# A change to a kernel

A Trainium2 kernel in raw Bass. Each change is traced through the code before it is run; then its result is given, and at the end why.

## The inputs

From the reference program:

~~~python
D_MODEL = 1024
BATCH = 1
SEQ = 256
DEPTH = 2
CTX_LEN = 256
GRID_W = 64
N_MIXERS = 2
N_HEADS = 8
HEAD_DIM = 64
V_DIM = 2 * HEAD_DIM
QK_WIDTH = N_HEADS * 2 * HEAD_DIM
V_WIDTH = N_HEADS * V_DIM
ROPE_THETA = 10000.0
ROPE_PAIRS = HEAD_DIM // 4
N_FOURIER_GROUPS = 4
FOURIER_GROUP = D_MODEL // N_FOURIER_GROUPS
D_FF = 2816
N_MOD = 9
Q_BLOCK = 128
EPS = 1e-6
N_ATTN_LAYERS = (DEPTH + N_MIXERS - 1) // N_MIXERS
N_FOURIER_LAYERS = DEPTH // N_MIXERS
DEPTH_2 = 1
CHUNK = 64
SB_BLOCK = 128
SB_HEADS = 8
SB_HEAD_DIM = 64
SB_WIDTH = SB_HEADS * SB_HEAD_DIM
RET_HEADS = 8
RET_QK_DIM = 64
RET_V_DIM = 128
RET_QK_WIDTH = RET_HEADS * RET_QK_DIM
RET_V_WIDTH = RET_HEADS * RET_V_DIM
IN_COLS = 3 * SB_WIDTH + 2 * RET_QK_WIDTH + 2 * RET_V_WIDTH
N_BRANCHES = 2
ROPE_BASE = 10000.0
N_GROUPS = 4
EXPERTS_PER_GROUP = 4
N_EXPERTS = N_GROUPS * EXPERTS_PER_GROUP
TOP_K_IN_GROUP = 2
D_FF_EXPERT = 512
_drawn_inputs = setup_inputs
def setup_inputs(seed=0):
    out = dict(first_inputs(seed))
    for name, value in second_inputs(seed + 1).items():
        if name != "x":
            out[name + "_2"] = value
    return out
def setup_inputs(seed=0):
    import zlib
    import numpy as np
    out = dict(_drawn_inputs(seed))
    spreads = {}
    factors = {'attn_q_g': 3.68,
     'attn_k_g': 4.026,
     'attn_lam_q1': 3.816,
     'attn_lam_k1': 5.071,
     'attn_lam_q2': 3.929,
     'attn_lam_k2': 8.0,
     'norm_mix_g_2': 2.679,
     'b_gate_2': 6.304,
     'ret_norm_g_2': 5.062,
     'norm_ffn_g_2': 3.184,
     'b_group_router_2': 4.149,
     'b_expert_router_2': 4.061,
     'norm_final_g_2': 2.841}
    for name, (base, spread) in spreads.items():
        noise = np.random.default_rng([zlib.crc32(name.encode()), seed]).standard_normal(out[name].shape)
        drawn = base * np.exp(spread * noise) if base else spread * noise
        out[name] = __import__('jax').numpy.asarray(drawn.astype(out[name].dtype))
    for name, factor in factors.items():
        out[name] = (out[name] * factor).astype(out[name].dtype)
    return out
~~~

## The kernel

This version passes the check below. Parts that the changes do not touch are left out, as marked.

~~~python
from contextlib import ExitStack
import numpy as np
import concourse.bass as bass
from concourse import mybir
F32 = mybir.dt.float32
F32R = mybir.dt.float32r
ALU = mybir.AluOpType
ACT = mybir.ActivationFunctionType
AX_X = mybir.AxisListType.X
P = 128
D = 1024
KD = D // P
# ... lines 13 to 19 left out
U = 4
# ... lines 21 to 23 left out
MOD_W = 256
MOD_UNITS = N_MOD * D // MOD_W
MOD_NEED = 2 * D // MOD_W
MOD_FIRST = 3 * D // MOD_W
MOD_BOTH = 2 * D // MOD_W
MOD_LATE = 8
MOD_JOBS = 2 * MOD_UNITS - MOD_FIRST + MOD_BOTH - MOD_LATE
# ... lines 31 to 51 left out
N_GROUPS = 4
IN_GROUP = 4
ONE_BLOCK = 2
QUARTERED = 1
STEPS = 6
WIDE_USERS = 8 * P + 6
EXP_FF = 512
BIG = 1e30
# ... lines 60 to 65 stand in the diff
HALF_UP = UP_SLABS // 2
SMALL = 4
THIRD = 5
ROOT_MEAN = 1.0 / 32
assert ROOT_MEAN ** 2 * D == 1.0
QUART = 6
QUARTER = P // 4
HALF = P // 2
XG_SLOTS = 3 * P
# ... lines 75 to 118 left out
CONST = {}
# ... lines 120 to 122 left out
    CONST[_name] = (_at, _n)
# ... lines 124 to 136 left out
def make_constants():
    c = np.zeros((P, N_CONST), np.float32)
    def put(name, a):
        at, n = CONST[name]
# ... lines 141 to 150 left out
    before = (i[:, None] < i[None, :]).astype(np.float32)
    put("keep", np.concatenate([before, np.ones((P, P)), before], 1))
    put("first", np.tile(np.array([4.0, 3.0, 2.0, 1.0]), (P, 1)))
# ... lines 154 to 242 left out
def build(nc, t, out):
    ph = phases()
# ... lines 245 to 248 left out
    with ExitStack() as ctx:
        place = [-(-nc.sbuf_base // TURN) * TURN]
        def sb(name, width, dt=F32, parts=P, at=None):
            where = place[0] if at is None else at
            if at is None:
                place[0] += 32 * -(-width // 8)
                assert place[0] <= 229344 - 32, (name, place[0])
            return nc.alloc_sbuf_tensor_at(name, [parts, width], dt, offset=where)
# ... lines 257 to 260 left out
        SLOT = KD * P
# ... lines 262 to 266 left out
        xs_at = place[0]
# ... lines 268 to 278 left out
        cst_at = place[0]
# ... lines 280 to 329 left out
        A = At(region)
# ... lines 331 to 354 left out
        A = At(region)
        A.at = modw_at
# ... lines 357 to 364 left out
        A = At(region)
# ... lines 366 to 378 left out
        router_at = A.at - 4 * (KD * 20) - 96
        yr = sb("yr", HEADS * SEQ, at=region)
        ret_sq = sb("ret_sq", HEADS * SEQ, at=sq_at)
        A = At(region)
        uhi = A("uhi", 2 * D, F32R)
        ulo = A("ulo", 2 * D, F32R)
        xghi = A("xghi", KD * XG_SLOTS, F32R)
        xglo = A("xglo", KD * XG_SLOTS, F32R)
        xg_small = A("xg_small", KD * P)
# ... lines 388 to 393 left out
        order = A("order", N_GROUPS * IN_GROUP + 1, mybir.dt.int32)
# ... lines 395 to 397 left out
        x_tok = sb("x_tok", 2 * D, at=sq_at)
        pmat = sb("pmat", 2 * SLOTS, F32R, at=rv_at)
        sg_small = sb("sg_small", SEQ, at=rv_at + 4 * (2 * SLOTS))
        hf_small = sb("hf_small", SEQ, at=rv_at + 4 * (2 * SLOTS + SEQ))
# ... lines 402 to 404 left out
        hf_third = sb("hf_third", SEQ, at=rv_at + 4 * (2 * SLOTS + 2 * SEQ))
        assert 2 * SLOTS + 3 * SEQ <= 2 * BOTH + 2 * BOTH and 5 * SEQ <= 2 * SLOTS
# ... lines 407 to 413 stand in the diff
            return ps[parts, 512 * b + first:512 * b + first + n]
        rope_table = cst[:, CONST["cosA"][0]:CONST["cosA"][0] + 2 * SEQ]
        modps = bank(7).rearrange("p (b c) -> p b c", c=2)
        landed = [sem(f"landed{u}") for u in range(U)]
# ... lines 418 to 424 left out
        mod_landed = [sem(f"mod_landed{s}") for s in range(U)]
# ... lines 426 to 447 left out
            return 32 + 16 * TILES * (n // TILES + 1)
        ret_shifted = in_x[0:2]
# ... lines 450 to 456 stand in the diff
        csil_ready = sem("csil_ready")
        eps_ready = sem("eps_ready")
# ... lines 459 to 463 left out
        moe_hi = sem("moe_hi")
        moe_lo = sem("moe_lo")
        moe_used = sem("moe_used")
# ... lines 467 to 481 left out
        def tn2(name, n=0):
            return tn(name, 2 * n).rearrange("p (h n) -> p h n", h=2)
# ... lines 484 to 497 left out
        def lanes(t):
            return 3 if t < IN_GROUP else 2
# ... lines 500 to 507 left out
        def wide_in(t):
            if t >= IN_GROUP:
                return (2, 3)
            return (0,) if t == ONE_BLOCK else (0, 1)
# ... lines 512 to 517 left out
        def silu_through(t, b):
            order = (0, SMALL, THIRD, 1) if t == 0 else blocks_in(t)
# ... lines 520 to 528 left out
        def up_pair(t, c):
            return up_at(t) + c
        def down_pair(t, c):
            return up_at(t + 1) + (UP_SLABS if t + 1 < STEPS else 0) + c
        def down_third(t, c):
            return up_at(t + 1) + (UP_SLABS if t + 1 < IN_GROUP else 0) + c
        def pair_slab(i, lane):
            j = (2 * i + lane) % RAWS
            return (raw if j < U else raw_more)[:, j % U * SLOT:(j % U + 1) * SLOT]
        def picked_slab(i, picked):
            j = 2 * i % RAWS
            return (raw if j < U else raw_more)[:, bass.ds(j % U * SLOT + picked, SLOT)]
# ... lines 541 to 549 stand in the diff
                SPLIT.append((b, i))
                USED[b, i] = len(USED) + 1
        def used_narrow(b, first):
            for i in range(first, first + HALF_UP):
                USED[b, i] = len(USED) + 1
        for t_ in range(STEPS + 1):
            for first in ((0, HALF_UP) if t_ < STEPS else ()):
                early = t_ == first == 0
                for c_ in range(HALF_UP if early else 0):
# ... lines 559 to 569 left out
        split_no = {x: q for q, x in enumerate(SPLIT)}
        THIRD_USED = {i: n for (b_, i), n in USED.items() if b_ in (THIRD, QUART)}
        def parts_through(q):
            return q + (3 if q else 2)
        def due(used):
            return next((q for q in range(RING, len(SPLIT)) if USED[SPLIT[q - RING]] >= used), len(SPLIT))
        def due_in(t, used):
            return min(due(used), split_no[wide_in(t + 1)[0], up_pair(t + 1, 0)] if t + 1 < STEPS else len(SPLIT))
        def written(t, b, c):
# ... lines 579 to 592 stand in the diff
        Y_ORDER = (0, 1, 2)
        PLACES = {0: 0, 1: 1, 2: 2, 3: 2}
        WEIGHTS = {0: 0, 1: 1, 2: 2, 3: 2, SMALL: 5, THIRD: 6, QUART: 7}
# ... lines 596 to 625 left out
        def turned_pair(q):
            return bank(4 + q % 2).rearrange("p (k h f) -> p k h f", k=2, h=2)
        def token_pair(x, q):
            return x[:, :].rearrange("p (h k f) -> p k h f", h=2, k=KD)[:, 2 * q:2 * q + 2]
# ... lines 630 to 632 left out
        def col(name, k=0):
            at = VEC[name] + k
            return cols[:, at:at + 1]
# ... lines 636 to 737 left out
        S = {}
# ... lines 739 to 776 left out
        def _(sp):
            def mod_unit(l, m, dst, landed_):
                sp.dma_start(dst.rearrange("p (k n) -> p k n", k=KD), k128(t["w_mod"][l])[:, :, bass.ds(m * MOD_W, MOD_W)]).then_inc(landed_, 16)
            def slab(r, u, nk, src, first=False):
                if not first:
                    sp.wait_ge(lo_ready, U * (r - 1) + u + 1)
                sp.dma_start(raw[:, u * SLOT:u * SLOT + nk * P].rearrange("p (k n) -> p k n", k=nk), src).then_inc(landed[u], 16)
# ... lines 784 to 810 left out
            def shifts_ret(name):
                def before(c):
# ... lines 813 to 827 left out
            def mod_load(r, u, lowest, jobs=range(MOD_JOBS)):
# ... lines 829 to 843 left out
                if job < 2 * MOD_BOTH + U:
                    if slot % 2:
                        sp.wait_ge(mod_rows, 5)
                    else:
                        sp.wait_ge(mod_jobs, 2 * MOD_BOTH - 2 + slot)
# ... lines 849 to 853 left out
            def late_units(js):
                for j in js:
                    if j == 0:
                        sp.wait_ge(slab_done, U * ph["l0f1.down2"][0])
                    if j == 4:
                        sp.wait_ge(mod_jobs, MOD_JOBS)
# ... lines 860 to 969 left out
            sp.wait_ge(slab_done, U * (ph["wout"][0] + 2))
            experts = {}
            def expert_at(t_, lane, ready):
                rank, p = rank_of(t_, lane), turn_of(t_, lane)
                p += N_GROUPS * rank + (1 if rank else 0)
                sp.wait_ge(S["rt_order"], ready)
                experts[t_, lane] = sp.value_load(order[0:1, p:p + 1], min_val=0, max_val=N_GROUPS * IN_GROUP - 1)
            def expert_rows(w, t_, lane):
                return w[0].rearrange("e (k p) n -> p e k n", p=P)[:, bass.ds(experts[t_, lane], 1)]
            def pair_load(i, lane, src):
                before = i - U
                if before >= 0:
                    splits = [split_no[b, before] for b in range(4) if (b, before) in split_no and (b in (1, lane) or b == 2 + lane)]
                    if splits:
                        sp.wait_ge(moe_lo, parts_through(max(splits)))
                    if lane and (SMALL, before) in USED:
# ... lines 986 to 995 stand in the diff
                if t_ == lane == 0 and c < 2:
                    for j, half_landed in enumerate((pair_landed(c, 0)[0], landed[0] if c else S["in_dft"])):
                        sp.dma_start(pair_slab(c, 0)[:, j * 512:(j + 1) * 512], w[:, :, 2 * c + j:2 * c + j + 1].rearrange("p a k n -> p (a k n)")).then_inc(half_landed, 16)
                    return
                src = w[:, :, 2 * (c % 4):2 * (c % 4) + 2].rearrange("p a k n -> p (a k) n")
                third_load(up_pair(t_, c), src) if lane == 2 else pair_load(up_pair(t_, c), lane, src)
            def down_load(t_, c, lane):
# ... lines 1003 to 1023 stand in the diff
            sp.wait_ge(S["fin_out"], 1)
            sp.dma_start(out[0, 0:P, :], out_t[:, 0:D]).then_inc(out_done, 16)
            sp.wait_ge(out_done, 32)
        @block.scalar
        def _(act):
            link_at = [0]
            def link(ins):
                link_at[0] += 1
                ins.then_inc(act_link, 1)
                act.wait_ge(act_link, link_at[0])
            def split_hi(r, u, nk, wait_done=True, at=0):
                act.wait_ge(landed[u], 16 * r + 16)
                if wait_done:
                    act.wait_ge(slab_done, U * (r - 1) + u + 1)
                nc.scalar.activation(hi[:, u * PITCH + at:u * PITCH + at + nk * P], raw[:, u * SLOT:u * SLOT + nk * P], ACT.Copy).then_inc(hi_ready, 1)
# ... lines 1039 to 1069 left out
            def mod_scale(r, u, lowest):
                if U * lowest < 2 * MOD_BOTH:
                    return
                act.wait_ge(mod_landed[u], 16 * r + 16 * (1 - 2 * MOD_BOTH // U + (0 if u % 2 else MOD_BOTH // 2)))
# ... lines 1074 to 1077 left out
            def row_copy(batch):
# ... lines 1079 to 1084 left out
                nc.scalar.activation(row_buffer(batch), bank(BATCH_BANK[batch], MOD_W), ACT.Copy).then_inc(mod_rows_copied, 1)
            def hidden_pair(r, p, T, j, split0, split1, part=None):
# ... lines 1087 to 1090 left out
                nc.scalar.activation(chunk(hhi, j, part=part or tok(T)), hf[:, p * BOTH:p * BOTH + T], ACT.Copy).then_inc(hhi_ready, 1)
                split1()
            def late_hi(late, k):
                s, gain, set_ = late
                if s == FOURIER_NORM:
                    nc.scalar.activation(chunk(nhi, k, part=X_COLS), chunk(xs, k, part=X_COLS), ACT.Copy, scale=gain(k)).then_inc(S["xf_ready"], 1)
# ... lines 1097 to 1099 left out
                nc.scalar.activation(chunk(nhi, k, part=X_COLS), chunk(xs, k, part=X_COLS), ACT.Copy, scale=gain(k)).then_inc(nhi_ready, 1)
            def hidden_pair_late(r, p, h, j, split0, split1):
# ... lines 1102 to 1105 left out
                nc.scalar.activation(chunk(hhi, j, part=H_COLS), hf[:, p * BOTH:p * BOTH + SEQ], ACT.Copy).then_inc(hhi_ready, 1)
                split1()
            def finish_hi(s, k):
# ... lines 1109 to 1112 left out
                nc.scalar.activation(fin_rest(k), out.bitcast(F32), ACT.Identity, scale=-1.0, bias=shift).then_inc(nhi_ready, 1)
# ... lines 1114 to 1232 left out
            def q_square(h):
# ... lines 1234 to 1241 left out
                nc.scalar.activation(q_pair(h)[:, 0:SEQ], bank(h % U, SEQ), ACT.Copy, scale=col("q_g")).then_inc(evacuated, 1)
# ... lines 1243 to 1245 left out
            def q_root():
                act.wait_ge(S["qk_var"], 4)
                nc.scalar.activation(tq[:, BOTH:BOTH + 4 * HEADS], tr[:, BOTH:BOTH + 4 * HEADS], ACT.Sqrt, scale=1.0 / 64).then_inc(S["qk_rstd"], 1)
# ... lines 1249 to 1256 left out
            def keep_v(c, half):
# ... lines 1258 to 1262 left out
                nc.scalar.activation(dst, bank(half).rearrange("p (t n) -> p t n", t=2), ACT.Copy).then_inc(evacuated, 1)
# ... lines 1264 to 1267 left out
            def exps(n):
# ... lines 1269 to 1271 left out
                for c in range(2):
                    ti = 2 * (n % 2) + c
                    nc.scalar.activation(ee[:, ti * BOTH:(ti + 1) * BOTH], bank(4 + ti), ACT.Exp, bias=mx[:, ti:ti + 1],
                                         scale=q_scale(n)[:, c:c + 1], accum_out=rsum[:, ti:ti + 1]).then_inc(S["exp_done"], 1)
            def turned_copy(n):
# ... lines 1277 to 1281 left out
                nc.scalar.activation(dst, bank(weight_bank(n)).rearrange("p (k n) -> p k n", k=4), ACT.Copy).then_inc(S["at_copied"], 1)
# ... lines 1283 to 1289 left out
            def o_hi(h):
                act.wait_ge(S["on_turned"], h + 1)
                nc.scalar.activation(chunk(nhi, h, part=slice(0, SEQ)), bank(TURN_BANK[h % TILES], SEQ), ACT.Copy, scale=gqk[:, 0:1]).then_inc(S["on_hi"], 1)
# ... lines 1293 to 1332 left out
            for g in range(FOURIER_GROUPS):
                act.wait_ge(S["y_done"], 2 * g + 1)
                nc.scalar.activation(spectrum(yt_hi, g, 0), bank(SPEC_BANK[g][0], SPEC_W), ACT.Copy, scale=rstd[:, 0:1]).then_inc(S["y_copied"], 1)
                act.wait_ge(S["y_done"], 2 * g + 2)
                nc.scalar.activation(spectrum(yt_hi, g, 1), bank(SPEC_BANK[g][1], SPEC_W), ACT.Copy, scale=rstd[:, 1:2]).then_inc(S["y_copied"], 1)
            def freq_hi(g, n):
                act.wait_ge(S["f_done"], n)
                nc.scalar.activation(frequencies(hhi, g), bank(FREQ_BANK[g], SEQ + 1), ACT.Copy).then_inc(S["f_hi"], 1)
                act.wait_ge(S["f_hi"], 2 * g + 1)
                nc.scalar.activation(chunk(hhi, FOURIER_GROUPS + g, part=H_COLS)[0:P - 1], turned_tokens(hhi, g), ACT.Copy).then_inc(S["f_hi"], 1)
# ... lines 1343 to 1345 left out
            nc.scalar.activation(edge_hi[:, :], bank(EDGE_BANK, SEQ, 0, slice(0, FOURIER_GROUPS)), ACT.Copy).then_inc(S["y_copied"], 1)
# ... lines 1347 to 1352 left out
            def rows_hi(k):
                act.wait_ge(nt_ready, scaled_before(6) + k + 1)
                nc.scalar.activation(chunk(nhi, k, part=slice(0, SEQ)), nt[:, (k % 2) * BOTH:(k % 2) * BOTH + SEQ], ACT.Copy).then_inc(nhi_ready, 1)
# ... lines 1356 to 1358 left out
            def beside(T):
                for c in range(4):
                    if T == SBO_AT[c]:
                        act.wait_ge(S["sbo_done"], c + 1)
                        nc.scalar.activation(chunk(nhi, c, part=X_COLS), bank(6, SEQ), ACT.Copy).then_inc(S["sb_hi"], 1)
# ... lines 1364 to 1398 left out
            def ret_hi(h):
                act.wait_ge(S["mix_full"], h + 1)
                nc.scalar.activation(chunk(nhi, h, part=X_COLS), yr[:, h * SEQ:(h + 1) * SEQ], ACT.Copy).then_inc(S["ro_hi"], 1)
# ... lines 1402 to 1405 left out
            def mix_hi(c):
                act.wait_ge(S["gate_raw"], c + 1)
                nc.scalar.activation(chunk(nhi, c, part=slice(0, SEQ)), gates[:, c * SEQ:(c + 1) * SEQ], ACT.Copy).then_inc(S["mix_hi"], 1)
# ... lines 1409 to 1411 left out
            for q in range(4):
# ... lines 1413 to 1416 left out
                nc.scalar.activation(token_pair(uhi, q), turned_pair(q), ACT.Copy).then_inc(S["xt_hi"], 1)
            act.wait_ge(var_ready, 15)
            act.wait_ge(S["xt_sq"], 8)
            for h in range(2):
                root = nc.scalar.activation(tn("inv", 2)[:, h:h + 1], tn("ss", 8)[:, 6 + h:7 + h], ACT.Sqrt, bias=tn("mean", 2)[:, h:h + 1], scale=1.0 / D)
# ... lines 1422 to 1426 left out
            def gather_hi(k, first):
                act.wait_ge(S["g_ps"], (0 if first else KD) + k + 1)
# ... lines 1429 to 1436 stand in the diff
                    act.wait_ge(S["m_hidden"], blocks_before(t_))
                else:
                    act.wait_ge(S["ws_ready"], 2 if b > 3 else 1)
                at = 5 * WEIGHTS[b] + 4
                nc.scalar.activation(sg_of(b), gate_of(b), ACT.Silu, scale=wslot[:, at:at + 1]).then_inc(S["m_silu"], 1)
            def hidden_hi(t_, b):
                act.wait_ge(S["m_turned"], blocks_through(t_, third_in(t_) if b > 3 else b))
                turned = turned_of(b).rearrange("p (q n) -> p q n", q=4) if b == QUART else turned_of(b)
                nc.scalar.activation(mh_of(0, t_, b), turned, ACT.Copy).then_inc(S["mh_hi_done"], 1)
            def half_slab_hi(i, j):
                act.wait_ge(pair_landed(i, 0)[0], 48)
                if j:
                    act.wait_ge(landed[0], 16 * (ph["wout"][0] + 3)) if i else act.wait_ge(S["in_dft"], 64)
                at = slice(j * 512, (j + 1) * 512)
                nc.scalar.activation(ring(True, i)[:, at], pair_slab(i, 0)[:, at], ACT.Copy).then_inc(moe_hi, 1)
            def moe_split_hi(q, picked):
                b, i = SPLIT[q]
                for lane in ((0, 1) if b == 1 else (b // 3,)):
                    act.wait_ge(*pair_landed(i, lane))
                if q >= RING:
                    act.wait_ge(moe_used, USED[SPLIT[q - RING]])
                src = picked_slab(i, picked) if b == 1 else pair_slab(i, b // 3)
                nc.scalar.activation(ring(True, q), src, ACT.Copy).then_inc(moe_hi, 1)
            def y_hi(b):
                act.wait_ge(moe_used, USED[b, down_pair(IN_GROUP - 1, DOWN_SLABS - 1)])
                for n in range(2):
                    at = side(b) * D + n * 512
                    nc.scalar.activation(uhi[:, at:at + 512], bank(Y_BANK[b] + n), ACT.Copy).then_inc(S["yo_hi"], 1)
            act.wait_ge(S["rt_order"], 1)
            picked = act.value_load(order[0:1, 4:5], min_val=0, max_val=SLOT)
# ... lines 1467 to 1469 left out
            for i in range(1, 4):
                gather_hi(2 * i, True)
                gather_hi(2 * i + 1, True)
                if i == 1:
                    for j in range(2):
# ... lines 1475 to 1480 stand in the diff
            nc.scalar.activation(tn("e2", 2), tn("d", 2), ACT.Exp).then_inc(S["rt_e2"], 1)
            def moe_step(q):
# ... lines 1483 to 1485 left out
                for t_ in range(STEPS):
                    for b in blocks_in(t_):
                        if q == due_in(t_, written(t_, b, HALF_UP - 1)):
# ... lines 1489 to 1500 left out
            for n in range(2):
                act.wait_ge(moe_used, USED[2, down_pair(STEPS - 1, DOWN_SLABS - 1)] - 1 + n)
                nc.scalar.activation(uhi[:, n * 512:(n + 1) * 512], bank(Y_BANK[2] + n), ACT.Copy).then_inc(S["yo_hi"], 1)
# ... lines 1504 to 1512 left out
            nc.scalar.activation(out_t[:, D:2 * D], out_t[:, D:2 * D], ACT.Copy, scale=tn("rstd", 2)[:, 1:2]).then_inc(rstd_ready, 1)
# ... lines 1514 to 1516 left out
        def _(dve):
            link_at = [0]
            def link(ins):
                link_at[0] += 1
                ins.then_inc(dve_link, 1)
                dve.wait_ge(dve_link, link_at[0])
            v = nc.vector
            def split_lo(r, u, nk, at=0):
                dve.wait_ge(hi_ready, U * r + u + 1)
                s = slice(u * PITCH + at, u * PITCH + at + nk * P)
                v.tensor_tensor(lo[:, s], raw[:, u * SLOT:u * SLOT + nk * P], hi[:, s].bitcast(F32), ALU.subtract).then_inc(lo_ready, 1)
# ... lines 1528 to 1594 left out
            def mod_job(r, u):
# ... lines 1596 to 1598 left out
                if U * r < 2 * MOD_BOTH:
# ... lines 1600 to 1602 left out
                    dve.wait_ge(mod_landed[2 * p], 16 * r + 16)
# ... lines 1604 to 1622 left out
                dve.wait_ge(mod_scaled, job + (1 - 2 * MOD_BOTH))
# ... lines 1624 to 1627 left out
                dve.wait_ge(mod_link, rest * job + (rest + 2 * MOD_BOTH * (KD - 1 - rest)))
# ... lines 1629 to 1904 left out
            def keep_k(u, h):
                v.tensor_scalar(qk[:, h * QKW + SEQ:(h + 1) * QKW], bank(u), col("k_g"), None, ALU.mult).then_inc(S["k_copied"], 1)
# ... lines 1907 to 1913 left out
                link(v.tensor_tensor(kx, kx, const("cosA"), ALU.mult))
# ... lines 1915 to 2164 left out
            def ret_scale(h):
                y = yr[:, h * SEQ:(h + 1) * SEQ]
                dve.wait_ge(S["ro_spread"], h + 1)
                v.scalar_tensor_tensor(out=y, in0=y, scalar=col("ret_norm", h), in1=bank(4 + h % 4, SEQ), op0=ALU.mult, op1=ALU.mult).then_inc(S["ro_scaled"], 1)
# ... lines 2169 to 2208 left out
            g3 = cols[:, VEC["norm_ffn"]:VEC["norm_ffn"] + KD].unsqueeze(2).to_broadcast([P, KD, 20])
            v.tensor_tensor(w3, w3, g3, ALU.mult).then_inc(S["router_scaled"], 1)
            plain("retout", gated(KD), first=mix)
# ... lines 2212 to 2218 stand in the diff
                link(v.reduce_sum(tn("mean", 2), tn("ss", 8)[:, 0:6].rearrange("p (q h) -> p h q", h=2), AX_X))
                v.tensor_scalar(tn("mean", 2), tn("mean", 2), 1.0 / D, EPS, ALU.mult, ALU.add).then_inc(var_ready, 1)
            def pair_rows(c):
# ... lines 2222 to 2225 left out
            plain("wout", add_to_x(SEQ, lambda c: [1.0]), side=pair_rows)
# ... lines 2227 to 2280 left out
            v.scalar_tensor_tensor(out=key, in0=counts, scalar=8.0, in1=const("first"), op0=ALU.mult, op1=ALU.add)
# ... lines 2282 to 2296 left out
            v.tensor_copy(order[:, 0:5], tn("now", 5)).then_inc(S["rt_order"], 1)
# ... lines 2298 to 2318 left out
            def place_tokens(a, b, slot="slot"):
                for h in range(2):
                    v.tensor_scalar(pmat[:, h * SLOTS + a:h * SLOTS + b], slot_row("iota")[:, a:b], tn(slot)[:, h:h + 1], None,
                                    ALU.is_equal).then_inc(S["rt_place"], 1)
# ... lines 2323 to 2333 left out
            v.tensor_copy(order[:, 5:17], sg_small[:, 220:232]).then_inc(S["rt_order"], 1)
            def gather_lo(k, first):
                dve.wait_ge(S["g_hi"], (0 if first else KD) + k + 1)
# ... lines 2337 to 2343 stand in the diff
                dve.wait_ge(moe_hi, parts_through(q))
                src = picked_slab(i, picked) if b == 1 else pair_slab(i, b // 3)
                v.tensor_tensor(ring(False, q), src, ring(True, q).bitcast(F32), ALU.subtract).then_inc(moe_lo, 1)
            for i in range(4):
                for j in range(2):
                    gather_lo(2 * i + j, True)
                    if i == 0:
                        dve.wait_ge(moe_hi, j + 1)
# ... lines 2352 to 2355 left out
                if i == 1:
                    for j in range(2):
                        dve.wait_ge(moe_hi, 3 + j)
# ... lines 2359 to 2368 stand in the diff
            turned_by = sg_small[:, 0:32].rearrange("p (h j g) -> p h j g", h=2, j=4)
            chosen_rank, shifted = tn2("chosen_rank", 4), tn2("shifted", 4)
# ... lines 2371 to 2397 left out
            w5 = tn2("w5", 5)
            dve.wait_ge(S["rt_exp"], 2)
            dve.wait_ge(S["rt_e2"], 2)
            v.tensor_tensor(in_turn[:, 1], in_turn[:, 1], tn2("e2", 1).to_broadcast([P, 2, 4]), ALU.mult)
            link(v.scalar_tensor_tensor(out=tn("den", 2), in0=tn("e2", 2), scalar=1.0, in1=tn("sum", 2), op0=ALU.add, op1=ALU.mult))
            v.tensor_tensor(in_turn[:, 0], in_turn[:, 0], in_turn[:, 1], ALU.add)
            v.tensor_copy(w5[:, :, 4:5], tn2("rstd", 1))
            link(v.reciprocal(tn("g1", 2), tn("den", 2)))
            v.tensor_tensor(w5[:, :, 0:4], in_turn[:, 0], tn2("g1", 1).to_broadcast([P, 2, 4]), ALU.mult).then_inc(S["rt_weights"], 1)
# ... lines 2407 to 2413 stand in the diff
                own = tn("own_turns", 4)
                dve.wait_ge(S["ws_ready"], 1)
# ... lines 2416 to 2419 left out
                link(v.tensor_scalar(own, slot_row("four"), float(ONE_BLOCK), None, ALU.is_equal))
# ... lines 2421 to 2426 left out
                ins.then_inc(S["ws_ready"], 1)
            def unused_places():
                v.memset(mh_third[:, QUARTERED % 2 * SEQ:(QUARTERED % 2 + 1) * SEQ].rearrange("p (q n) -> p q n", q=4)[:, :, QUARTER:HALF], 0.0).then_inc(S["ws_ready"], 1)
            def hidden(t_, b):
                dve.wait_ge(moe_used, written(t_, b, UP_SLABS - 1))
# ... lines 2432 to 2444 left out
            def small_add(t_):
                dve.wait_ge(moe_used, USED[SMALL, down_pair(t_, DOWN_SLABS - 1)])
# ... lines 2447 to 2451 left out
            def third_add(t_):
                dve.wait_ge(moe_used, THIRD_USED[down_third(t_, DOWN_SLABS - 1)])
# ... lines 2454 to 2458 left out
            def x_add(h):
                dve.wait_ge(S["sc_done"], h + 1)
                x = x_tok[:, h * D:(h + 1) * D]
                v.tensor_tensor(x, x, ps[:, (4 + 2 * h) * 512:(6 + 2 * h) * 512], ALU.add).then_inc(S["x_added"], 1)
            def moe_step(q):
# ... lines 2464 to 2471 stand in the diff
                    for b in blocks_in(t_):
                        if q == due_in(t_, written(t_, b, UP_SLABS - 1)):
                            if t_ == 0 and b == SMALL:
# ... lines 2475 to 2481 stand in the diff
                    if t_ < IN_GROUP and q == due(THIRD_USED[down_third(t_, DOWN_SLABS - 1)]):
                        third_add(t_)
                for b in (0, 1):
                    if q == due(USED[b, down_pair(IN_GROUP - 1, DOWN_SLABS - 1)]):
                        y_lo(b)
                for h in range(2):
                    if q == due(USED[3, up_pair(STEPS - 1, (HALF_UP - 1, HALF_UP + 1)[h])] + 1):
# ... lines 2489 to 2494 left out
            def gain_row(n):
                at = slice(D + n * 512, D + (n + 1) * 512)
                v.tensor_tensor(out_t[:, at], x_tok[:, at], gfin[:, n * 512:(n + 1) * 512], ALU.mult).then_inc(S["x_added"], 1)
# ... lines 2498 to 2519 left out
        def _(pe):
# ... lines 2521 to 3141 left out
            def chunk_rows(k):
                if k == 0:
                    pe.wait_ge(S["router_scaled"], 1)
                pe.wait_ge(evacuated, U * ph["wout"][0] + k + 1)
                q = k // 2
                if k % 2 == 0 and q >= 2:
                    pe.wait_ge(S["xt_lo"], q - 1)
# ... lines 3149 to 3157 left out
            plain("wout", part=slice(0, SEQ), chunk_ready=lambda k: pe.wait_ge(S["mix_lo"], k + 1),
# ... lines 3159 to 3166 left out
            before, ones = const("keep", P), const("ones")
            pe.matmul(bank(1, 20), ones, sel[:, 0:20], start=True, stop=False)
            pe.matmul(bank(1, 20), ones, sel[:, 20:40], start=False, stop=True).then_inc(S["rt_counts"], 1)
            pe.matmul(bank(0, 40), before, sel, start=True, stop=False)
            pe.matmul(bank(0, 20, 20), ones, sel[:, 0:20], start=False, stop=True).then_inc(S["rt_counts"], 1)
# ... lines 3172 to 3178 stand in the diff
                    pe.wait_ge(S["g_lo"], max(KD + k - 3, KD))
                elif k >= 4:
                    pe.wait_ge(S["g_lo"], k - 3)
                for j, u in enumerate((uhi, ulo)):
                    for h in range(2):
                        ins = pe.matmul(o, u[:, h * D + k * P:h * D + (k + 1) * P], pmat[:, h * SLOTS + n0:h * SLOTS + n0 + n],
                                        start=(j == h == 0), stop=(j == h == 1))
# ... lines 3186 to 3192 stand in the diff
                ins.then_inc(S["sm_ps"], 1)
            def slab_split(b, i):
                q = split_no[b, i]
# ... lines 3196 to 3205 left out
            def up_first(c):
                h_, l_ = ring(True, c), ring(False, c)
                for j in range(2):
                    o, xh, xl, w, first, last = up_operands(0, c, j)
                    pe.wait_ge(moe_hi, 2 * c + j + 1)
                    pe.wait_ge(S["g_lo"], 2 * c + j + 1)
# ... lines 3212 to 3215 left out
                ins.then_inc(moe_used, 1)
            def up_wide(t_, c, b):
# ... lines 3218 to 3228 left out
                ins.then_inc(moe_used, 1)
            def up_narrow(t_, c, b):
# ... lines 3231 to 3250 left out
                ins.then_inc(moe_used, 1)
            def down_wide(t_, c, b):
# ... lines 3253 to 3260 left out
                ins.then_inc(moe_used, 1)
            def down_narrow(t_, c, b):
# ... lines 3263 to 3271 left out
                if b == QUART:
                    pe.wait_ge(S["ws_ready"], 3)
# ... lines 3274 to 3278 left out
                ins.then_inc(moe_used, 1)
# ... lines 3280 to 3289 left out
            def scatter_large(h):
                if h == 0:
                    pe.wait_ge(S["yo_lo"], 4)
                    pe.wait_ge(S["ys_added"], added(IN_GROUP - 1, THIRD))
# ... lines 3294 to 3299 left out
                ins.then_inc(S["sc_done"], 1)
            def slot_weight_sums(b):
# ... lines 3302 to 3308 stand in the diff
            pe.wait_ge(S["rt_place"], 2)
            for k in range(4):
                gather(k, True)
            pe.wait_ge(S["xt_lo"], 3)
            for c in range(4):
                if c:
                    pe.wait_ge(S["g_lo"], 2 * c + 2)
                up_first(c) if c < 2 else up_wide(0, c, 0)
# ... lines 3317 to 3335 stand in the diff
                for first in ((0, HALF_UP) if t_ else (HALF_UP,)):
                    for b in narrow_in(t_):
                        if t_ == 1 and first == 0 and b != SMALL:
                            for x in wide_in(0):
                                turn_hidden(0, x)
                        for c in range(first, first + HALF_UP):
                            up_narrow(t_, c, b)
# ... lines 3343 to 3349 stand in the diff
                            scatter_large((c - HALF_UP + 1) // 2)
                if t_ == 0:
                    continue
                if t_ == STEPS - 1:
                    pe.wait_ge(S["x_added"], 2)
                for b in narrow_in(t_ - 1):
                    if b != SMALL:
                        for x in wide_in(t_):
# ... lines 3358 to 3366 left out
            pe.wait_ge(S["mh_hi_done"], blocks_before(STEPS))
            pe.wait_ge(S["mh_lo_done"], lows_before(STEPS))
            for c in range(DOWN_SLABS):
                down_wide(STEPS - 1, c, 3)
            for n in range(2):
# ... lines 3372 to 3378 left out
                ins.then_inc(moe_used, DOWN_SLABS - 1 if n == 0 else 1)
# ... lines 3380 to 3406 left out
~~~

## The check

Each version is built for the chip and then run in the instruction-level simulator with its race detector on. The run must end, and the outputs must be finite and agree with the reference within bounds. A version can fail by a data race, a semaphore race, a deadlock, NaN or inf, wrong values, a read of memory that it has not written, or a refusal by the build. The simulator fills memory that was never written with NaN and refuses most reads of bytes that still belong to an earlier tile.

## Change 1, to the kernel above

~~~diff
--- before.py
+++ after.py
@@ -60,6 +60,8 @@
 SLOTS = 5 * P
 SLOTS_FIRST = 2 * P
 RAWS = 8
+SPARE = 3
+THIRD_RING = U + SPARE
 RING = 6
 UP_SLABS = 8
 DOWN_SLABS = 4
@@ -407,7 +409,10 @@
         y_small = sb("y_small", 512, at=cst_at + 4 * CONST["blk64"][0])
         mh_hi = sb("mh_hi", 2 * 1024, F32R, at=xs_at)
         mh_lo = sb("mh_lo", 2 * 1024, F32R, at=xs_at + 4 * 2 * 1024)
+        raw_early = sb("raw_early", 4 * SLOT, at=xs_at)
         raw_third = sb("raw_third", 4 * SLOT, at=region)
+        raw_spare = [sb(f"raw_spare{n}", SLOT, at=at) for n, at in enumerate((cst_at + 4 * CONST["cosA"][0], A.at, A.at + 4 * SLOT))]
+        assert A.at + 8 * SLOT <= router_at
         raw_more = sb("raw_more", U * SLOT, at=nhi_at)
         ps = ctx.enter_context(nc.psum_tensor("ps", [P, 8 * 512], F32))
         def bank(b, n=512, first=0, parts=slice(0, P)):
@@ -450,7 +455,6 @@
         def times_ret_shifted(j):
             return times_shifted(2 * HEADS - 1) + 2 * 16 * TILES * (j // 2 + 1)
         x_squared = sem("x_squared")
-        third_landed = landed
         in_vec = sem("in_vec")
         in_const = sem("in_const")
         cols_ready = sem("cols_ready")
@@ -541,9 +545,16 @@
         def pair_landed(i, lane):
             return slot_landed[(2 * i + lane) % RAWS], 16 * (2 * i // RAWS + 3)
         def third_slab(i):
-            return raw_third[:, i % U * SLOT:(i % U + 1) * SLOT]
+            if i < U:
+                return raw_early[:, i * SLOT:(i + 1) * SLOT]
+            j = (i - U) % THIRD_RING
+            return raw_third[:, (j - SPARE) * SLOT:(j - SPARE + 1) * SLOT] if j >= SPARE else raw_spare[j][:, :]
         def third_at(i):
-            return third_landed[i % U], 16 * (ph["wout"][0] + 2 + i // U + 1 + (0 if i % U else 1))
+            u, before = i % (2 * U), i // (2 * U)
+            if u < U:
+                return landed[u], 16 * (ph["wout"][0] + 2 + before + 1 + (0 if u else 1))
+            u -= U
+            return mod_landed[u], 16 * ((MOD_JOBS - 1 - u) // U + 1 - 2 * MOD_BOTH // U + (0 if u % 2 else MOD_BOTH // 2) + before + 1)
         SPLIT, USED = [], {}
         def used_wide(bs, i):
             for b in bs:
@@ -579,14 +590,18 @@
             return USED[third_in(t) if b > 3 else b, up_pair(t, c)]
         def added(t, b):
             return 2 * t + (1 if b == SMALL else 2)
+        def narrow_turn(t):
+            return HALF_UP + (1 if t == ONE_BLOCK else 0)
         def turned_at(t, b):
             if b >= SMALL:
-                return USED[wide_in(t)[-1], up_pair(t, HALF_UP)] + 1
+                return USED[wide_in(t)[-1], up_pair(t, narrow_turn(t))] + 1
             if t == STEPS - 1:
                 return USED[3, down_pair(t - 1, 0)] + 1
             return USED[SMALL, down_pair(t - 1, DOWN_SLABS - 1) if t else up_pair(1, HALF_UP - 1)] + 1
         def first_bank(k):
             return (6, 7, 2, 3)[k % 4]
+        def second_bank(k):
+            return (7, 2, 4, 5)[k % 4]
         GATE_BANK = {0: 0, 1: 1, 2: 0, 3: 1}
         UP_BANK = {0: 0, 1: 1, 2: 0, 3: 1}
         Y_BANK = {0: 4, 1: 6, 2: 4, 3: 4, SMALL: 2, THIRD: 3}
@@ -986,10 +1001,12 @@
                         sp.wait_ge(moe_used, USED[SMALL, before])
                 sp.dma_start(pair_slab(i, lane), src).then_inc(pair_landed(i, lane)[0], 16)
             def third_load(i, src):
-                if i < U:
+                if i == 0:
+                    sp.wait_ge(moe_hi, 4)
+                if i == U + SPARE:
                     sp.wait_ge(S["g_ps"], 2 * KD)
-                else:
-                    sp.wait_ge(moe_used, THIRD_USED[i - U])
+                if i >= 2 * U:
+                    sp.wait_ge(moe_used, THIRD_USED[i - (THIRD_RING if i >= U + THIRD_RING else 2 * U)])
                 sp.dma_start(third_slab(i), src).then_inc(third_at(i)[0], 16)
             def up_load(t_, c, lane):
                 w = expert_rows(t["w_exp_gate_2"] if c < 4 else t["w_exp_up_2"], t_, lane)
@@ -1003,21 +1020,36 @@
                 src = expert_rows(t["w_exp_down_2"], t_, lane)[:, :, c].rearrange("p a n -> p (a n)")
                 third_load(down_third(t_, c), src) if lane == 2 else pair_load(down_pair(t_, c), lane, src)
             TOGETHER = ((0, 0), (0, 1), (1, 0), (1, 1), (0, 2), (1, 2), (2, 0), (2, 1), (2, 2), (3, 2), (3, 1), (3, 0))
-            for lane in range(3):
+            thirds = [(t_ - d, c, d) for t_ in range(IN_GROUP + 1) for d in range(2) if 0 <= t_ - d < IN_GROUP for c in range(DOWN_SLABS if d else UP_SLABS)]
+            def next_thirds(n):
+                for t_, c, down in thirds[:n]:
+                    if c == down == 0:
+                        expert_at(t_, 2, 2)
+                    (down_load if down else up_load)(t_, c, 2)
+                del thirds[:n]
+            for lane in range(2):
                 expert_at(0, lane, 2 if lane else 1)
                 for c in range(HALF_UP):
                     up_load(0, c, lane)
-            for t_ in range(STEPS):
-                for first in ((0, HALF_UP) if t_ else (HALF_UP,)):
+            next_thirds(HALF_UP + SPARE + 2)
+            for lane in (1, 0):
+                for c in range(HALF_UP, UP_SLABS):
+                    up_load(0, c, lane)
+            next_thirds(2)
+            for t_ in range(1, STEPS):
+                for first in (0, HALF_UP):
                     for c, lane in TOGETHER:
-                        if lane < lanes(t_):
+                        if lane < 2:
                             if c == first == 0:
                                 expert_at(t_, lane, 2)
                             up_load(t_, first + c, lane)
-                if 0 < t_:
-                    for c, lane in TOGETHER:
-                        if lane < lanes(t_ - 1):
-                            down_load(t_ - 1, c, lane)
+                        elif t_ < IN_GROUP:
+                            next_thirds(1)
+                for c, lane in TOGETHER:
+                    if lane < 2:
+                        down_load(t_ - 1, c, lane)
+                    elif t_ <= IN_GROUP:
+                        next_thirds(1)
             for lane in (1, 0):
                 for c in range(DOWN_SLABS):
                     down_load(STEPS - 1, c, lane)
@@ -1429,8 +1461,8 @@
                 at = k * XG_SLOTS + (0 if first else SLOTS_FIRST)
                 n = SEQ if first else P
                 if not first:
-                    nc.scalar.activation(xg_small[:, k * P:(k + 1) * P], bank(4 + k % 4, P, P), ACT.Copy, scale=col("norm_ffn", k))
-                nc.scalar.activation(xghi[:, at:at + n], bank(first_bank(k) if first else 4 + k % 4, n), ACT.Copy, scale=col("norm_ffn", k)).then_inc(S["g_hi"], 1)
+                    nc.scalar.activation(xg_small[:, k * P:(k + 1) * P], bank(second_bank(k), P, P), ACT.Copy, scale=col("norm_ffn", k))
+                nc.scalar.activation(xghi[:, at:at + n], bank(first_bank(k) if first else second_bank(k), n), ACT.Copy, scale=col("norm_ffn", k)).then_inc(S["g_hi"], 1)
             def silu(t_, b):
                 act.wait_ge(moe_used, written(t_, b, HALF_UP - 1))
                 if t_:
@@ -1475,6 +1507,8 @@
                         half_slab_hi(1, j)
                 else:
                     moe_split_hi(i, None)
+                if i == 2:
+                    nc.scalar.activation(token_pair(x_tok, 3), turned_pair(3), ACT.Copy).then_inc(S["xt_hi"], 1)
             act.wait_ge(S["sm_ps"], 1)
             nc.scalar.activation(smat[:, :], ps[:, 4 * 512:4 * 512 + 5 * SEQ], ACT.Copy).then_inc(S["sm_done"], 1)
             act.wait_ge(S["rt_e2"], 1)
@@ -2212,7 +2246,8 @@
             mix_lo(KD - 1)
             def pair_lo(q):
                 dve.wait_ge(S["xt_hi"], q + 1)
-                v.tensor_copy(token_pair(x_tok, q), turned_pair(q))
+                if q < 3:
+                    v.tensor_copy(token_pair(x_tok, q), turned_pair(q))
                 v.tensor_tensor(token_pair(ulo, q), turned_pair(q), token_pair(uhi, q).bitcast(F32), ALU.subtract).then_inc(S["xt_lo"], 1)
             def early_mean():
                 dve.wait_ge(S["xt_sq"], 6)
@@ -2337,7 +2372,7 @@
                 at = k * XG_SLOTS + (0 if first else SLOTS_FIRST)
                 n = SEQ if first else P
                 at = slice(at, at + n)
-                v.scalar_tensor_tensor(out=xglo[:, at], in0=bank(first_bank(k) if first else 4 + k % 4, n), scalar=col("norm_ffn", k), in1=xghi[:, at].bitcast(F32),
+                v.scalar_tensor_tensor(out=xglo[:, at], in0=bank(first_bank(k) if first else second_bank(k), n), scalar=col("norm_ffn", k), in1=xghi[:, at].bitcast(F32),
                                        op0=ALU.mult, op1=ALU.subtract).then_inc(S["g_lo"], 1)
             def moe_split_lo(q, picked):
                 b, i = SPLIT[q]
@@ -2359,10 +2394,9 @@
                         at = slice(j * 512, (j + 1) * 512)
                         v.tensor_tensor(ring(False, 1)[:, at], pair_slab(1, 0)[:, at], ring(True, 1)[:, at].bitcast(F32), ALU.subtract).then_inc(moe_lo, 1)
                     pair_lo(3)
-                if i == 2:
-                    place_tokens(SLOTS_FIRST, SLOTS)
-                    dve.wait_ge(S["rt_order"], 1)
-                    picked = dve.value_load(order[0:1, 4:5], min_val=0, max_val=SLOT)
+            place_tokens(SLOTS_FIRST, SLOTS)
+            dve.wait_ge(S["rt_order"], 1)
+            picked = dve.value_load(order[0:1, 4:5], min_val=0, max_val=SLOT)
             def by_group(x):
                 return x.rearrange("p h (g j) -> p h j g", g=4)
             spread, placed = (sg_small[:, at:at + 32].rearrange("p (h j g) -> p h j g", h=2, j=4) for at in (64, 96))
@@ -2407,7 +2441,7 @@
             def slot_weights():
                 w = wslot[:, 0:25].rearrange("p (b n) -> p b n", n=5)
                 dve.wait_ge(S["ws_ps"], 1)
-                link(v.tensor_copy(w, bank(3, 25).rearrange("p (b n) -> p b n", n=5)))
+                link(v.tensor_copy(w, bank(1, 25).rearrange("p (b n) -> p b n", n=5)))
                 v.tensor_tensor(w[:, :, 0:4], w[:, :, 0:4], w[:, :, 4:5].to_broadcast([P, 5, 4]), ALU.mult).then_inc(S["ws_ready"], 1)
             def small_weights():
                 low, high, first, then = slice(0, HALF), slice(HALF, P), slice(15, 20), slice(20, 25)
@@ -2464,8 +2498,7 @@
                 if q == U:
                     for k in range(KD):
                         gather_lo(k, False)
-                        if k == 5:
-                            slot_weights()
+                    slot_weights()
                 if q == U + 1:
                     small_weights()
                 for t_ in range(STEPS):
@@ -2475,7 +2508,7 @@
                                 unused_places()
                             hidden(t_, b)
                     for b in wide_in(t_):
-                        if q == due(turned_at(t_, b)):
+                        if q == due(turned_at(t_, b)) - (0 if t_ else 3):
                             hidden_lo(t_, b)
                     if t_ < IN_GROUP and q == due(USED[SMALL, down_pair(t_, DOWN_SLABS - 1)]):
                         small_add(t_)
@@ -3172,7 +3205,7 @@
             idle(8, 2)
             def gather(k, first):
                 n0, n = (0, SLOTS_FIRST) if first else (SLOTS_FIRST, SEQ)
-                o = bank(first_bank(k) if first else 4 + k % 4, n)
+                o = bank(first_bank(k) if first else second_bank(k), n)
                 if first:
                     pe.wait_ge(S["xt_lo"], k // 2 + 1)
                 if not first:
@@ -3186,7 +3219,8 @@
                 ins.then_inc(S["g_ps"], 1)
             def turn_places():
                 pe.wait_ge(S["rt_place"], 4)
-                pe.wait_ge(S["g_lo"], KD - 1)
+                pe.wait_ge(S["xt_hi"], 5)
+                pe.wait_ge(S["g_lo"], KD)
                 for b in range(5):
                     for h in range(2):
                         ins = pe.transpose(ps[:, 4 * 512 + b * SEQ + h * P:4 * 512 + b * SEQ + (h + 1) * P], pmat[:, h * SLOTS + b * P:h * SLOTS + (b + 1) * P].bitcast(F32), const("ident"))
@@ -3302,7 +3336,7 @@
                 if b == 0:
                     pe.wait_ge(S["rt_weights"], 1)
                 for h in range(2):
-                    ins = pe.matmul(bank(3, 5, 5 * b), pmat[:, h * SLOTS + b * P:h * SLOTS + (b + 1) * P].bitcast(F32), tn2("w5", 5)[:, h],
+                    ins = pe.matmul(bank(1, 5, 5 * b), pmat[:, h * SLOTS + b * P:h * SLOTS + (b + 1) * P].bitcast(F32), tn2("w5", 5)[:, h],
                                     start=(h == 0), stop=(h == 1))
                 if b == 4:
                     ins.then_inc(S["ws_ps"], 1)
@@ -3317,19 +3351,19 @@
                 if c < 2:
                     gather(2 * c + 4, True)
                     gather(2 * c + 5, True)
-                if c == 2:
-                    turn_places()
-            pe.wait_ge(S["sm_done"], 1)
+            turn_places()
             for k in range(KD):
+                if k == 2:
+                    pe.wait_ge(S["sm_done"], 1)
                 gather(k, False)
-                if 1 <= k < 6:
-                    slot_weight_sums(k - 1)
-            pe.wait_ge(S["ws_ready"], 1)
+                if k >= 3:
+                    slot_weight_sums(k - 3)
             for b in narrow_in(0):
                 for c in range(HALF_UP):
                     if b == SMALL:
                         pe.wait_ge(S["g_lo"], KD + 2 * c + 2)
                     up_narrow(0, c, b)
+            pe.wait_ge(S["ws_ready"], 1)
             for c in range(HALF_UP):
                 up_wide(0, c, 1)
             for t_ in range(STEPS):
@@ -3343,7 +3377,7 @@
                     for c in range(first, first + HALF_UP):
                         for b in wide_in(t_):
                             up_wide(t_, c, b)
-                        if c == HALF_UP:
+                        if c == narrow_turn(t_):
                             for x in narrow_in(t_):
                                 turn_hidden(t_, x)
                         if t_ == STEPS - 1 and c in (HALF_UP - 1, HALF_UP + 1):
~~~

### Trace

1. The diff, hunk by hunk.
   - Constants: `SPARE = 3`, `THIRD_RING = 7`.
   - SBUF: `raw_early` (4 slots at `xs_at`) and three `raw_spare` slots, at cosA and twice past `A.at`.
   - `third_slab` and `third_at`: 11 places, and eight semaphores `landed[0..3]` and `mod_landed[0..3]`.
   - Schedule helpers: `narrow_turn`, `turned_at`, `second_bank` = (7,2,4,5).
   - SP: `third_load` waits, and the `thirds` queue with `next_thirds`.
   - ACT: second gather banks, and the copy of `x_tok` pair 3.
   - DVE: that copy removed, `place_tokens` later, slot sums read from bank 1, `hidden_lo(0, b)` three splits earlier.
   - PE: `turn_places` later with new waits, `sm_done` at k = 2, `ws_ready` after the narrow blocks, turn at `narrow_turn`.

2. Third numbering. `thirds` runs up0 (8), up1, down0, up2, down1, up3, down2, down3: 4·8 + 4·4 = 48 loads. By `down_third`, down0 follows up1 and down3 follows down2, so queue position and index i agree if `up_at` counts that way (its line is left out). `c == down == 0` calls `expert_at` before the first up of each t, so `experts[t, 2]` exists for its downs.

3. Third slots. i = 0..3 go to `raw_early`; 4,5,6 to the spares; 7..10 to `raw_third` 0..3; 11 to spare 0 again, previous holder 4. Waits: i = 8,9,10 wait for use of 0,1,2; i = 11 waits `THIRD_USED[4]`; i = 47 waits for 40, and (47-4)%7 = (40-4)%7 = 1. Slot reuse is covered.

4. Third semaphores. i and i+8 share one. i = 8 waits for 0, which PE had to see landed. i = 11 shares with 3 and waits for 4, consumed later on PE; i = 15 shares with 7 and waits for 8. So no two loads on one semaphore are in flight together.

5. Starting values. `landed[0]` carries one extra increment, the second half of slab 1; third 0 waits `moe_hi` 4, after ACT consumed that half, so the extra 1 for u = 0 fits. For `mod_landed`, the last printed job wait is 16r + 16(1 - 4 + e), with e = 4 for even u and 0 for odd; r = (MOD_JOBS-1-u)//4 with MOD_JOBS = 68. The new base is the same count, plus `before + 1`. Whether `late_units` also increments these is in a line left out; nothing printed contradicts the base.

6. `raw_early` against `mh_hi`, `mh_lo` at the same bytes: 4096 floats each way. Can hidden results land before thirds 0..3 are used? `hidden_hi` waits `m_turned`, incremented by PE after the narrow up matmuls of t = 0, which include thirds 0..3. The Trainium skill's TensorE page states that matmuls start and complete in program order, so those reads are finished. Entry to the bytes: `moe_hi` 4 follows ACT's `g_hi` 3 and 4, hence the gathers from the already turned tokens. Closed for the printed users of xs.

7. `raw_third` covers uhi and ulo (4·1024 floats). Its first load, i = 7, waits `g_ps` 16, both gathers complete. Spares 1 and 2 are bounded by the assert against `router_at`: A.at + 8·SLOT bytes, exactly two slots of 4 KiB. Spare 0 begins at cosA; the order of later constants is left out.

8. SP order. `next_thirds(9)` puts i = 7 and 8 before up slabs 4..7. Could they need those slabs? i = 7 needs the second gather, which needs places, `sm_done` and `rt_weights`, none from slabs 4..7. i = 8 needs third 0 used: PE reaches it after block 0's slabs 0..3 and SMALL's slabs 0..3, all loaded. Next, 9 and 10 need thirds 1 and 2.

9. Middle and end trips. In t = 1, third 11 after pair 9 waits third 4: narrow second half of t = 0, whose pairs 4..7 are queued earlier. Third 15 waits 8, whose SMALL predecessors use pairs 8..11, queued. Third 19 waits 12; third 23 waits 16, down0. Totals are 11 + 12 + 12 + 12 = 47 through t = 3, and the last one goes in t = 4's down pass; the remaining calls find an empty list. No cycle here.

10. `hidden_lo(0, b)` moved earlier. Splits 0..15 serve t = 0; `turned_at` is one past SMALL's up of t = 1, so `due` gives 16 + 6 = 22, now 19. PE needs only splits 0..15 before that turn. Pair 11 reuses pair 7, whose splits are below 16. Hidden (0, 0) and (0, 1) come at `due_in` = min(.., 16). ACT splits 19..21 wait on uses of splits 13..15, not on DVE's split 19, so ACT can reach its high half. Closed.

11. Banks of `turn_places`: 2048 + 1280 columns, banks 4, 5 and half of 6. `g_lo` 8 frees the first-gather banks; DVE's pair 3 read sits before gather_lo 4, so it is finished too. `xt_hi` 5 covers the ACT copy of bank 5. Earlier `xt_hi` waits reach at most 4, all below the new increment.

12. `x_tok` pair 3 by ACT: `x_add` waits `sc_done`, incremented by PE long after its `xt_hi` 5 wait, so write before read holds. The ACT read of bank 5 and DVE's `pair_lo(3)` are ordered by nothing printed: gather 5 needs only `xt_lo` 3. Both are reads. The PSUM page warns that two engines reading one bank and quadrant can collide on the chip. That is a possible hazard, not a data conflict over a write; the bytes read do not change.

13. Second gather: k = 0,1 in banks 7 and 2, freed by `g_lo` 8. k = 2,3 in 4 and 5 after `sm_done`. k = 4 reuses 7 under `g_lo` 9, and k = 7 reuses 5 under `g_lo` 12. ACT and DVE both use `second_bank`, so indices agree.

14. Narrow up of t = 0 starts with SMALL at `g_lo` ≥ 12 while gathers 4..7 may still stand in 7, 2, 4, 5. Does SMALL's gate lie in bank 2? `gate_of` and the narrow bank lines are left out. The new set skips bank 3, but that settles nothing. Left open. THIRD starts after SMALL's c = 3 wait of `g_lo` 16, so it is safe.

15. Slot sums in bank 1: PE waits `rt_weights`, after DVE's routing; `up_wide(0, c, 1)` uses bank 1 only after `ws_ready` 1, set after DVE's read. DVE reaches `slot_weights` after all eight gather_lo; PE's sum 4 follows gather 7, which needs only `g_lo` 12. No cycle. The silu weights still wait `ws_ready` 2.

16. `place_tokens` and `picked` moved: PE wants `rt_place` 4 only in `turn_places`, after c = 3, whose split 3 DVE does first. `picked` is used from q = 4. `narrow_turn` gives 5 for t = 2 in both PE and `turned_at`.

17. Weighing: slots, semaphores and order close. Open are bank 2 beside SMALL's gate and the unordered reads of bank 5, both possible and neither shown certain. The riskiest new access is `raw_early` under `mh_hi`, closed by the `m_turned` wait in `hidden_hi`. The forecast is a pass.

Verdict before the run: it passes the check (chance of passing: 66 in 100).

### Result

The version failed with a data race.

~~~text
PsumBankConflict: PSUM bank conflict (core 0): Activation READ(ps) and the earlier DVE READ(ps) both use PSUM bank 5, partitions 0-31, and nothing orders them: the earlier instruction is DVE instruction #1738 and engine Activation is only synchronized with DVE instructions through #1733.
Prior Instruction I-9492 : DVE TensorTensor wait:S[xt_hi]>=4 out=[dt.float32r@ulo_146_set+768:[[2048, 128], [128, 2], [1024, 2], [1, 128]]] in=[dt.float32@ps_set+2560:[[4096, 128], [1, 512]], dt.float32@uhi_145_set+768:[[2048, 128], [128, 2], [1024, 2], [1, 128]]] op=AluOpType.subtract  update:S[xt_lo]++1
Current Instruction I-5218 : ACT Activation out=[dt.float32@x_tok_159_set+768:[[2048, 128], [128, 2], [1024, 2], [1, 128]]] in=[dt.float32@ps_set+2560:[[4096, 128], [1, 512]], 0, 1, 0] func=ActivationFunctionType.Copy  update:S[xt_hi]++1
~~~

## Trying a fix

Step 12 found this pair: DVE's `pair_lo(3)` subtract (`xt_hi` >= 4, `xt_lo`++) and ACT's new `x_tok` copy (`xt_hi`++) both read bank 5, unordered. ACT must wait for `xt_lo` 4, the subtract's own increment; that keeps the copy on ACT.

~~~diff
--- before.py
+++ after.py
@@ -1509,4 +1509,5 @@
                     moe_split_hi(i, None)
                 if i == 2:
+                    act.wait_ge(S["xt_lo"], 4)
                     nc.scalar.activation(token_pair(x_tok, 3), turned_pair(3), ACT.Copy).then_inc(S["xt_hi"], 1)
             act.wait_ge(S["sm_ps"], 1)
~~~

`xt_lo` reaches 4 only when the subtract has read bank 5. That subtract needs `xt_hi` 4, `g_hi` 4 and `moe_hi` 4, all given by ACT before its i == 2 pass, so the wait closes no cycle. PE still waits for `xt_hi` 5 before it overwrites the bank. The first fault may hide another: SMALL's gate bank beside gather 5's bank 2 stays unseen, as do the constants under `raw_spare0`. A pass is more likely than not. Chance of passing: 83 in 100.

The patched version passed the check.

The run confirms that waiting for `xt_lo` 4 orders ACT's copy after DVE's subtract, without deadlock; the patched version was not run on a chip. This cures the fault: the two bank 5 reads can no longer overlap, and the copy stays on ACT. ACT's later work in its queue now also stands behind that wait. The forecast's two worries, SMALL's gate bank and the constants under the first spare slot, rest on left-out lines; the check found no fault in either.

## Why change 1 failed

The rule that decides the case is the checker's and that of the Trainium skill's PSUM page: two engines on one bank and quadrant at the same time collide, reads against reads included. On a chip such an overlap raises `PSUM_COLLISION`, and colliding readers mostly get wrong data. Before the change DVE made both reads on its own queue, after `dve.wait_ge(S["xt_hi"], q + 1)` had ordered them behind ACT's earlier read.

The trace in hindsight. Step 12 found the exact pair and weighed it wrongly: "That is a possible hazard, not a data conflict over a write; the bytes read do not change." The PSUM page it cites says that colliding readers mostly get wrong data, and ScalarE-read with VectorE-read is among its measured collisions. Step 17 then ranked the pair as merely possible, though the detector asks only whether an order exists. Step 12 had already shown that none is printed: the `xt_lo` 3 behind gather 5 stops one short of `pair_lo(3)`.

Step 14 left bank 2 open beside SMALL's gate. The patched version keeps those lines and passes, so the check found no conflict there; the chip side is not run.

Two slips did not decide the result. Step 5 gives `MOD_JOBS` as 68, but 2·36 - 12 + 8 - 8 is 60; the comparison of the two counts holds for either number. Step 15's "The silu weights still wait `ws_ready` 2" holds only for `b > 3` at t = 0; the wide blocks wait for 1.

To carry over. When a PSUM read moves from one engine to another, check that every access of that bank and quadrant by another engine, reads included, is ordered with it, directly or through a chain of waits; two unordered reads by ScalarE and VectorE can still collide.
